# A change to a kernel

A Trainium2 kernel in raw Bass. Each change is traced through the code before it is run; then its result is given, and at the end why.

## The inputs

From the reference program:

~~~python
D_MODEL = 1024
BATCH = 1
SEQ = 512
DEPTH = 2
CHUNK = 64
Q_BLOCK = 128
HEAD_DIM = 64
N_HEADS_DIFF = 4
DIFF_V_DIM = 2 * HEAD_DIM
N_HEADS_SB = 8
N_HEADS_FOX = 8
W_DIFF = N_HEADS_DIFF * DIFF_V_DIM
W_SB = N_HEADS_SB * HEAD_DIM
W_FOX = N_HEADS_FOX * HEAD_DIM
D_MIX = W_DIFF + W_SB + W_FOX
ROT_DIM = HEAD_DIM // 4
ROPE_THETA = 500000.0
NORM_EPS = 1e-6
IN_SPLITS = [W_DIFF, W_DIFF, W_DIFF, W_DIFF,
             W_SB, W_SB, W_SB, W_SB,
             W_FOX, W_FOX, W_FOX, W_FOX,
             N_HEADS_FOX]
D_IN = sum(IN_SPLITS)
DEPTH_2 = 1
D_RNN = 1024
N_LRU_BLOCKS = 16
LRU_BLOCK = D_RNN // N_LRU_BLOCKS
CONV_WIDTH = 4
LRU_C = 8.0
ATTN_GROUPS = ((128, 1), (512, 4), (2048, 16))
N_GROUPS = len(ATTN_GROUPS)
HEADS_PER_GROUP = 4
HEAD_DIM_2 = 128
ATTN_WIDTH = N_GROUPS * HEADS_PER_GROUP * HEAD_DIM_2
ATTN_OUT_WIDTH = HEADS_PER_GROUP * HEAD_DIM_2
ROPE_DIM = HEAD_DIM_2 // 4
N_BRANCHES = 2
D_FF = ((8 * D_MODEL // 3 + 255) // 256) * 256
EPS = 1e-6
def setup_inputs(seed=0):
    out = dict(first_inputs(seed))
    for name, value in second_inputs(seed + 1).items():
        if name != "x":
            out[name + "_2"] = value
    return out
def setup_inputs(seed=0):
    import zlib
    import numpy as np
    out = dict(_drawn_inputs(seed))
    spreads = {}
    factors = {'diff_subln': 2.907,
     'pre_mix_norm_2': 3.445,
     'b_rg_2': 38.574,
     'b_ig_2': 27.355,
     'post_mix_norm_2': 5.13,
     'pre_ffn_norm_2': 12.353,
     'post_ffn_norm_2': 55.121,
     'conv_b_2': 4.478}
    for name, (base, spread) in spreads.items():
        noise = np.random.default_rng([zlib.crc32(name.encode()), seed]).standard_normal(out[name].shape)
        drawn = base * np.exp(spread * noise) if base else spread * noise
        out[name] = __import__('jax').numpy.asarray(drawn.astype(out[name].dtype))
    for name, factor in factors.items():
        out[name] = (out[name] * factor).astype(out[name].dtype)
    return out
~~~

## The kernel

This version passes the check below. Parts that the changes do not touch are left out, as marked.

~~~python
import math
import numpy as np
import concourse.bass as bass
from concourse import mybir
S, D, P = 512, 1024, 128
TT, DC = S // P, D // P
DEPTH, HD = 2, 64
KINDS = ("diff", "sb", "fox")
ROT1, ROT2 = 16, 32
H2, G2 = 4, 3
D_FF = 2816
FC = D_FF // P
# ... lines 13 to 15 left out
COLS = 512
# ... lines 17 to 23 left out
def plan():
    groups, steps, blocks = [], [], []
    def dense(tag, rows, orient, **more):
        g = dict(tag=tag, n=rows // BC, orient=orient, index=len(groups), first=len(blocks), **more)
# ... lines 28 to 32 left out
        out.append(("drain", len(groups) - 1))
# ... lines 34 to 49 left out
    def tile_by_tile(dense_steps):
        *rest, one, two, drain = dense_steps
        return rest + [blk[:4] + ((j,),) for j in range(4) for blk in (one, two)] + [drain]
    def attention(l, kind):
        return [("att", l, kind, n, part) for n in range(ATT_STEPS[kind]) for part in range(2)]
    def project(tag, l, ki, m=0):
        turn = KINDS[ki] == "diff" and tag == "qk"
        out = dense(tag, DC, "tok" if turn or tag == "v" else "feat", l=l, kind=KINDS[ki], ki=ki, m=m)
        return out + ([("rope", len(groups) - 1)] if turn else [])
    def output(l, ki):
        return [st for m in range(2) for st in dense("o", 4, "tok", l=l, kind=KINDS[ki], ki=ki, m=m)]
    for l in range(DEPTH):
# ... lines 62 to 67 left out
        for ki, kind in enumerate(KINDS):
# ... lines 69 to 75 left out
            else:
                parts = [(project("qk", l, 2, 1), 15), (project("g", l, 2), done)]
                *ahead, block, drain = output(l, 1)
                left = [block, drain]
# ... lines 80 to 88 left out
    steps += dense("xr", DC, "feat", m=0)
    lru = [("lru", part, c) for part in ("decide", "decay", "scale", "scan") for c in range(DC)]
    parts = [(dense("xr", DC, "feat", m=1), DC // 2), (dense("gr", DC, "feat", m=0, which=0), DC),
             (dense("gr", DC, "feat", m=1, which=0), 2 * DC), (dense("gate", DC, "feat", m=0, which=0), 3 * DC + 3),
             (dense("gate", DC, "feat", m=1, which=0), 3 * DC + 6)]
    first_mix = dense("mix", DC, "feat", m=0, which=0)
    steps += weave(parts + [(first_mix[:2], len(lru))], lru) + first_mix[2:]
    steps += dense("mix", DC, "feat", m=1, which=0)
    steps.append(("angles",))
    for g in range(G2):
        for tag in ("q2", "k2"):
            steps += dense(tag, DC, "tok", g=g)
            steps += [("rope", len(groups) - 1)]
        steps += dense("v2", DC, "tok", g=g)
    steps += attention(2, "dil")
    for m in range(2):
        steps += dense("gate", DC, "feat", m=m, which=1)
    for m in range(2):
        steps += dense("mix", 4, "feat", m=m, which=1)
        steps.append(("mixsplit", m))
    steps += dense("o2", DC, "tok", m=0) + tile_by_tile(dense("o2", DC, "tok", m=1))
    steps.append(("post", 2))
    steps.append(("norm", 3))
    for m in range(FC // 2):
        steps += dense("ffn", DC, "feat", m=m)
    steps += dense("down", FC, "tok", m=0) + tile_by_tile(dense("down", FC, "tok", m=1))
    steps.append(("post", 3))
    late, pending = [], None
    for st in steps:
# ... lines 118 to 123 left out
        elif pending is not None and st[0] == "block" and st[4][-1] == 3:
# ... lines 125 to 127 left out
    used, full, use = [0] * 8, [0] * 8, {}
    maps = 0
    def take(key, bank, signal=True):
        use[key] = (bank, used[bank], full[bank] + 1 if signal else None)
        used[bank] += 1
        full[bank] += 1 if signal else 0
# ... lines 134 to 137 left out
    for st in steps:
        if st[0] == "drain":
            g = groups[st[1]]
            for j in range(4):
                take(("dense", st[1], j), j, signal=j < 3)
# ... lines 143 to 159 left out
        elif st[0] == "att":
# ... lines 161 to 194 left out
            if kind == "fox" and factors_at(n, part) is not None:
# ... lines 196 to 225 left out
def build(nc, x, wstream, w_ff, f_bias, lam_vec, subln, gains, post_gains, masks, ident_in, sel_in, rope1, positions,
# ... lines 227 to 230 left out
    def at(name, shape, dt, offset=None):
        size = int(np.prod(shape[1:])) * mybir.dt.size(dt)
        if offset is None:
            offset = cursor[0]
            cursor[0] += (size + 63) // 64 * 64
        return nc.alloc_sbuf_tensor_at(name, list(shape), dt, offset=offset)
    x_res = at("x_res", [P, TT, D], f32)
    vhl = at("vhl", [P, TT, 8, 2, HD], f32r, cursor[0] - TT * D * 4)
    mix = x_res[:, :, :].rearrange("p t (a s) -> p (t a) s", s=S)
    act_at = cursor[0]
    act_hl = at("act_hl", [P, DC, 2, S], f32r)
    y_ffn = at("y_ffn", [P, TT, D], f32, act_at)
# ... lines 243 to 246 left out
    probs = at("probs", [P, 10, S], f32)
    pt_hl = at("pt_hl", [P, 2, TT + 1, S], f32r, probs_at + 4 * S * 4)
    tok_tmp = probs[:, 0:4, :]
    sig = probs[:, 0:8, :]
    ff_in, ff_log = probs[0:8, 4, :], probs[0:8, 5, :]
    probs_t = probs[:, 6:9, :]
# ... lines 253 to 259 left out
    y_acc = at("y_acc", [P, TT, D], f32)
# ... lines 261 to 292 left out
    g_post = at("g_post", [P, D], f32)
# ... lines 294 to 305 left out
    wg = probs[:, 0:4, :].rearrange("p a (b n) -> p (a b) n", n=P)
    bg = at("bg", [P, 2, DC], f32)
    lam8 = at("lam8", [P, 3, DC], f32)
    stat = at("stat", [P, 64], f32)
# ... lines 310 to 315 left out
    bank = [nc.alloc_psum_tensor(f"bank{i}", [P, S], f32) for i in range(8)]
# ... lines 317 to 320 left out
    s_first = nc.alloc_semaphore("first")
    s_dve_step = nc.alloc_semaphore("dve_step")
    s_act_step = nc.alloc_semaphore("act_step")
# ... lines 324 to 338 left out
    s_x_new = nc.alloc_semaphore("x_new")
    s_h_scale = nc.alloc_semaphore("h_scale")
# ... lines 341 to 355 left out
    s_am_done = nc.alloc_semaphore("am_done")
    s_mult_done = nc.alloc_semaphore("mult_done")
    s_lru_val = nc.alloc_semaphore("lru_val")
    s_lru_high = nc.alloc_semaphore("lru_high")
    s_lru_low = nc.alloc_semaphore("lru_low")
    s_lam_log = nc.alloc_semaphore("lam_log")
    s_lam8_ready = nc.alloc_semaphore("lam8_ready")
    s_ang_ready = nc.alloc_semaphore("ang_ready")
    s_sin_done = nc.alloc_semaphore("sin_done")
    s_mix_high = nc.alloc_semaphore("mix_high")
    s_mix_low = nc.alloc_semaphore("mix_low")
    s_hid_val = nc.alloc_semaphore("hid_val")
    s_hid_high = nc.alloc_semaphore("hid_high")
    s_hid_low = nc.alloc_semaphore("hid_low")
# ... lines 370 to 375 stand in the diff
    bank_free = [nc.alloc_semaphore(f"bank_free{i}") for i in range(8)]
    def full(key):
        return bank_full[USE[key][0]], USE[key][2]
    def drained(key):
        return bank_free[USE[key][0]], USE[key][1] + 1
    def earlier(key):
        return bank_free[USE[key][0]], USE[key][1]
    def tile_full(g, j):
        if j < 3:
            return full(("dense", g, j))
        return s_block_used, GROUPS[g]["first"] + GROUPS[g]["n"]
    def bank_of(key):
        return bank[USE[key][0]]
    def freed(key):
        return bank_free[USE[key][0]]
# ... lines 391 to 394 left out
    def group_drained(g):
        return [drained(("dense", g["index"], j)) for j in range(4)]
    def group_turned(g):
        return [drained(("rope", g["index"], j)) for j in range(4)]
    def geometry(kind, a, i):
        first = max(i - 1, 0) if kind == "dil" and a == 0 else 0
        return first, i + 1 - first
# ... lines 402 to 418 left out
        both = vhl[:, j].rearrange("p (q a) h d -> p q (a h) d", a=2)
# ... lines 420 to 434 left out
    LAST = [group("o", l=l, ki=len(KINDS) - 1, m=1)["index"] for l in range(DEPTH)]
    LAST += [group("o2", m=1)["index"], group("down", m=1)["index"]]
    AFTER_NORM = {("qk", 0, 0, 0): 0, ("qk", 1, 0, 0): 1, ("xr", 0, 0, 0): 2, ("ffn", 0, 0, 0): 3}
    def values_before(gi):
        n = 0
        for st in STEPS:
            if st == ("drain", gi):
# ... lines 442 to 455 left out
    def o_end(l, kind):
# ... lines 457 to 459 left out
        return g["first"] + g["n"]
# ... lines 461 to 481 left out
    def whole(t):
        return t if isinstance(t, bass.AP) else t[tuple(slice(None) for _ in t.shape)]
    with nc.Block() as block:
        @block.sync
        def _(sp):
            for t in range(TT):
                sp.dma_start(x_res[:, t, :], x.rearrange("b (t p) d -> p (b t) d", p=P)[:, t, :]).then_inc(x_in[t], 16)
                if t == 0:
                    for dst, src in FIRST:
                        sp.dma_start(whole(dst), whole(src)).then_inc(s_first, 16)
            for b in range(RING):
                if b == 2:
                    for dst, src in CONSTS:
                        sp.dma_start(whole(dst), whole(src)).then_inc(s_consts, 16)
                sp.dma_start(w_raw[:, b, :], wstream[b]).then_inc(loaded[b], 16)
            def q_twice(g):
                for j in (0, 2):
                    p = 2 * g["m"] + j // 2
                    sp.wait_ge(s_qk_high, MARKS["qk_high", (g["index"], j)])
                    for a in range(2):
                        own, other = slice(a * HD, (a + 1) * HD), slice((1 - a) * HD, (2 - a) * HD)
                        sp.dma_start(q_dup[other, p, a, :].bitcast(f32), q_dup[own, p, a, :].bitcast(f32))\
                            .then_inc(s_q_twice[g["m"]], 16)
            twice = {g["first"] + g["n"] - 1 + (1 if g["kind"] == "diff" else 0): g for g in GROUPS if g["tag"] == "qk"}
            for b in range(RING, NB):
                sp.wait_ge(s_block_used, b - RING + 1)
                sp.dma_start(w_raw[:, b % RING, :], wstream[b]).then_inc(loaded[b % RING], 16)
# ... lines 509 to 517 stand in the diff
                pool.wait_ge(s_high_done, b + 1)
                nc.gpsimd.tensor_tensor(
                    w_hl[:, slot, 1].rearrange("p c n -> p (c n)"), w_raw[:, slot, :],
                    w_hl[:, slot, 0].rearrange("p c n -> p (c n)").bitcast(f32),
                    ALU.subtract).then_inc(s_low_done, 1)
            with pool.Fori(0, NB // RING) as turn:
                for slot in range(RING):
                    low(turn * RING + slot, slot)
            for b in range(NB // RING * RING, NB):
                low(b, b % RING)
        @block.tensor
        def _(pe):
            def three(out_ap, hi, lo, feat, start, stop):
                (wh, wl), (ah, al) = hi, lo
                if feat:
# ... lines 533 to 538 left out
            def product(b, gi, k, tiles):
                g = GROUPS[gi]
                A, w = operand(g), w_hl[:, b % RING]
                if tiles[0] == 0:
# ... lines 543 to 545 left out
                    if g["tag"] == "mix":
                        if g["which"] == 0:
                            pe.wait_ge(s_lru_low, last)
                        else:
                            pe.wait_ge(*drained(("Y", 2, "dil", last - 1)))
# ... lines 551 to 554 left out
                if tiles[0] == 0 and (g["tag"], g.get("l", 0), g.get("ki", 0), g.get("m", 0)) in AFTER_NORM:
                    for c in range(k * BC, (k + 1) * BC):
                        pe.wait_ge(*drained(("norm", AFTER_NORM[g["tag"], g.get("l", 0), g.get("ki", 0), g.get("m", 0)], c)))
                if tiles[0] == 0:
                    pe.wait_ge(s_low_done, b + 1)
                for j in tiles:
                    if k == 0:
                        if earlier(("dense", gi, j))[1] > 0:
                            pe.wait_ge(*earlier(("dense", gi, j)))
                    js = slice(j * P, (j + 1) * P)
                    for cc in range(BC):
                        c, feat = k * BC + cc, g["orient"] == "feat"
                        ws, as_ = (js, slice(None)) if feat else (slice(None), js)
                        mm = three(bank[j][:, :], (w[:, 0, cc, ws], w[:, 1, cc, ws]),
                                   (A[:, c, 0, as_], A[:, c, 1, as_]), feat,
                                   start=(c == 0), stop=(c == g["n"] * BC - 1))
                    if k == g["n"] - 1 and j < 3:
                        mm.then_inc(filled(("dense", gi, j)), 1)
                if tiles[-1] == 3:
                    mm.then_inc(s_block_used, 1)
            def keep_busy(done, n):
                pe.wait_ge(*drained(done))
                for _ in range(n):
                    pe.matmul(bank[0][:, :], mask_b[:, len(MASKS), :], mask_b[:, 0:4, :].rearrange("p a n -> p (a n)"),
                              start=True, stop=True)
            def norm_turn(i, part):
                if i > 0 and part == 0:
                    keep_busy(("dense", LAST[i - 1], 0), 10)
# ... lines 583 to 585 left out
                for t in range(TT):
                    if part == 0 and i > 0 and t > 0:
                        keep_busy(("dense", LAST[i - 1], 0), 5)
                    if part == 0:
                        pe.wait_ge(s_h_rows, i * TT + t + 1)
                    for c in NORM_CHUNKS[part]:
                        tr = pe.matmul(bank_of(("norm", i, c))[:, t * P:(t + 1) * P], x_res[:, t, c * P:(c + 1) * P],
# ... lines 593 to 595 left out
                if i > 0 and part == 0:
                    keep_busy(("dense", LAST[i - 1], 0), 4)
# ... lines 598 to 618 left out
            def scores(l, kind, n):
                p, i = n // 4, row_tile(kind, n)
                for a in unit_maps(kind):
                    first, nb = geometry(kind, a, i)
# ... lines 623 to 625 left out
                    rows, keys = slice(i * P, (i + 1) * P), slice(first * P, (first + nb) * P)
# ... lines 627 to 634 left out
                    masked = [kb for kb in range(first, first + nb) if mask_of(kind, a, i, kb)]
                    for kb in masked:
                        cols = slice((kb - first) * P, (kb - first + 1) * P)
                        mm = pe.matmul(to[:, cols], mask_b[:, len(MASKS), :],
# ... lines 639 to 641 left out
            def turn(l, kind, n, a):
# ... lines 643 to 646 left out
                pe.wait_ge(*drained(("S", l, kind, n, 1 if kind == "diff" else a)))
                for kb in range(nb):
                    tr = pe.transpose(to[:, kb * P:(kb + 1) * P],
                                      probs[:, p_slot(kind, n, a), kb * P:(kb + 1) * P], ident[:, :])
                tr.then_inc(filled(("T", l, kind, n, a)), 1)
            def values(l, kind, n):
# ... lines 653 to 656 left out
                for a in value_maps(kind):
                    first, nb = geometry(kind, a, i)
                    pe.wait_ge(*drained(("T", l, kind, n, a)))
                    slot = USE["map", l, kind, n, a] % 3
                    for kb in range(nb):
                        keys = slice(kb * P, (kb + 1) * P)
                        v, at_ = (v2, (a * H2 + p) * P) if kind == "dil" else (vv, p * P)
                        mm = pe.matmul(to[:, 0:P], probs_t[:, slot, keys], v[:, first + kb, at_:at_ + P],
# ... lines 665 to 667 left out
            def pair_values(l, kind, p, a):
                if earlier(("O", l, kind, p, a))[1] > 0:
                    pe.wait_ge(*earlier(("O", l, kind, p, a)))
                pe.wait_ge(*drained(("T", l, kind, 4 * p + 3, a)))
                for kb in range(TT):
                    to = bank[BO][:, kb * P:S].rearrange("p (i q) -> p i q", q=P)
# ... lines 674 to 687 left out
            def heads_turn(l, kind, p):
# ... lines 689 to 691 left out
                pe.wait_ge(*drained(("O", l, kind, 4 * p + 3)))
# ... lines 693 to 706 left out
            for st in STEPS:
# ... lines 708 to 720 left out
                elif st[0] == "att":
                    _, l, kind, n, part = st
                    if part == 0:
# ... lines 724 to 738 left out
                        if kind == "fox" and factors_at(n, part) is not None:
                            row_factors(l, kind, factors_at(n, part))
                    else:
# ... lines 742 to 747 left out
                        if kind == "fox" and factors_at(n, part) is not None:
                            row_factors(l, kind, factors_at(n, part))
                        if n in HEADS_AT[kind] and kind in ("diff", "dil"):
                            heads_turn(l, kind, HEADS_AT[kind].index(n))
        @block.scalar
        def _(act):
            step = [0]
            def link(ins):
                step[0] += 1
                ins.then_inc(s_act_step, 1)
                act.wait_ge(s_act_step, step[0])
            def high(b):
                if b >= NB:
                    return
                act.wait_ge(loaded[b % RING], 16 * (b // RING + 1))
# ... lines 763 to 770 stand in the diff
                return nc.scalar.activation(stat[:, at_ + 8 + t:at_ + 9 + t], stat[:, at_ + 4 + t:at_ + 5 + t],
                                            ACT.Exp, scale=-0.5)
            def norm_row(i, t):
                if i == 0:
# ... lines 775 to 781 stand in the diff
                    act.wait_ge(s_setup, 1)
                    for t in range(TT):
                        norm_row(0, t)
                    act.wait_ge(s_first, 16 * len(FIRST))
                act.dma_start(g_post[:, :], post_gains[i:i + 1, :].partition_broadcast(P)).then_inc(s_gain_in, 16)
                if i > 0:
                    act.wait_ge(s_block_used, norm_blocks(i))
            def norm_high(i, part):
                for c in NORM_CHUNKS[part]:
                    act.wait_ge(*full(("norm", i, c)))
                    nc.scalar.activation(act_hl[:, c, 0, :], bank_of(("norm", i, c))[:, :], ACT.Copy,
                                         scale=g_pre[:, i, c:c + 1]).then_inc(s_norm_high, 1)
            def forget(l):
                act.wait_ge(*full(("ff", l)))
                nc.scalar.activation(ff_log, bank_of(("ff", l))[32:40, :], ACT.Copy).then_inc(s_ff_low, 1)
                act.wait_ge(*drained(("ff", l)))
# ... lines 798 to 802 left out
            def drain(gi):
# ... lines 804 to 817 left out
                for j in range(4):
                    act.wait_ge(*tile_full(gi, j))
                    ps = bank[j]
                    done = freed(("dense", gi, j))
# ... lines 822 to 846 left out
                    elif tag == "ffn" and j < 2:
# ... lines 848 to 850 left out
                        nc.scalar.activation(probs[:, j, :], ps[:, :], ACT.Silu).then_inc(done, 1)
                    elif tag == "ffn":
                        n = 2 * g["m"] + j - 2
                        act.wait_ge(s_hid_val, n + 1)
                        nc.scalar.activation(hid_hl[:, n, 0, :], probs[:, j, :], ACT.Copy).then_inc(s_hid_high, 1)
                if tag == "g":
                    act.preload_act_table_set("sigmoid_and_others" if g["kind"] == "sb" else "natural_log_exp_and_others")
            def qk_high(g, j, ps):
                p, heads_ = 2 * g["m"] + j // 2, (slice(0, HD), slice(HD, P))
# ... lines 860 to 868 left out
            def rope(gi):
                g = GROUPS[gi]
                for j in range(4):
# ... lines 872 to 878 left out
                    nc.scalar.activation(dst[:, g["g"] * H2 + j, :], ps[:, :], ACT.Copy, scale=scale)\
                        .then_inc(freed(("rope", gi, j)), 1)
            def soften(l, kind, n):
# ... lines 882 to 884 left out
                for a in unit_maps(kind):
                    _, nb = geometry(kind, a, row_tile(kind, n))
                    row = probs[:, p_slot(kind, n, a), 0:nb * P]
# ... lines 888 to 897 left out
                    nc.scalar.activation(ps if in_bank else row, ps, ACT.Exp, bias=nmax[:, par, b:b + 1],
                                         accum_out=sums[:, par, a:a + 1])\
                        .then_inc(s_soft if in_bank else freed(("S", l, kind, n, a)), 1)
            def turned(l, kind, n, a):
# ... lines 902 to 919 left out
                nc.scalar.activation(probs_t[:, m % 3, 0:nb * P], ps, ACT.Copy).then_inc(freed(("T", l, kind, n, a)), 1)
            def row_rms(l, n):
                act.wait_ge(s_pv_done, USE["map", l, "diff", n, 0] + 1)
                link(nc.scalar.activation(y_sq[:, :], bank[BO][:, 0:P], ACT.Square, accum_out=stat[:, 16:17]))
                link(nc.scalar.activation(stat[:, 17:18], stat[:, 16:17], ACT.Ln, bias=eps[:, 0:1], scale=1.0 / P))
                nc.scalar.activation(stat[:, 18 + n % 2:19 + n % 2], stat[:, 17:18], ACT.Exp, scale=-0.5)\
                    .then_inc(s_rms, 1)
            def y_half(l, kind, p, a):
# ... lines 928 to 930 left out
                rows, other = (slice(a * HD, (a + 1) * HD) for a in (a, 1 - a))
                nc.scalar.activation(raw_of(kind)[rows, p, 1, :], bank[BO][other, :], ACT.Copy).then_inc(s_y_half, 1)
            def heads(l, kind, p):
                if kind == "dil":
                    act.wait_ge(*full(("Y", l, kind, p)))
                    ps = bank_of(("Y", l, kind, p))
                    src = ps[:, :]
                else:
                    if kind == "diff":
                        act.wait_ge(*drained(("Y", l, kind, p)))
                    else:
                        act.wait_ge(s_gated, MARKS["gated", (l, kind, p)])
                    src = y_tmp[:, :]
                if p == 0 and kind in ("diff", "dil") and (l, kind) != (0, KINDS[0]):
                    act.wait_ge(s_block_used, o_end(l, kind))
                nc.scalar.activation(y_of(kind)[:, p, 0, :], src, ACT.Copy).then_inc(s_y_high, 1)
            def lru(part, c):
                if part == "decide":
# ... lines 949 to 953 left out
                    nc.scalar.activation(xpad[:, c, PAD:], bank_of(("r", c))[:, :], ACT.Sigmoid,
                                         bias=bg[:, 0, c:c + 1]).then_inc(freed(("r", c)), 1)
# ... lines 956 to 958 left out
                    nc.scalar.activation(probs[:, 4 + c % 2, :], bank_of(("i", c))[:, :], ACT.Sigmoid,
                                         bias=bg[:, 1, c:c + 1]).then_inc(freed(("i", c)), 1)
                elif part == "decay":
                    act.wait_ge(*drained(("r", c)))
# ... lines 963 to 967 left out
                elif part == "scale":
                    act.wait_ge(s_am_done, c + 1)
                    nc.scalar.activation(lru_am[:, c, 1, :], lru_am[:, c, 1, :], ACT.Sqrt, scale=-1.0)\
                        .then_inc(s_mult_done, 1)
                else:
                    act.wait_ge(s_lru_val, c + 1)
                    nc.scalar.activation(lru_hl[:, c, 0, :], gelu[:, c, :], ACT.Copy).then_inc(s_lru_high, 1)
            def first_half(i):
                y = y_ffn if i == 3 else y_acc
                if i == 2:
                    act.wait_ge(s_mix_low, DC)
                    act.dma_start(x_res[:, :, :], x_spill).then_inc(s_x_back, 16)
                for t in range(TT):
                    act.wait_ge(*drained(("dense", LAST[i] - 1, t)))
# ... lines 982 to 994 stand in the diff
                    norm_row(i + 1, TT - 1)
            for st in STEPS:
                if st[0] == "block":
                    if st[4][0] == 0:
                        high(st[1] + 2)
                elif st[0] == "drain":
                    drain(st[1])
                    if st[1] + 1 in LAST:
                        first_half(LAST.index(st[1] + 1))
                elif st[0] == "norm":
                    norm(st[1])
                elif st[0] == "normturn":
                    if st[1:] == (0, 0):
                        high(0)
# ... lines 1009 to 1040 left out
                elif st[0] == "spill":
                    act.dma_start(x_spill, x_res[:, :, :]).then_inc(s_spilled, 16)
                    if st[1] == 2:
                        act.dma_start(wg, w_gates).then_inc(s_wg_in, 16)
                elif st[0] == "xback":
                    act.wait_ge(s_pv_done, USE["map", st[1], "fox", 3, 1] + 1)
                    src = x_spill if st[1] else x.rearrange("b (t p) d -> p (b t) d", p=P)
                    act.dma_start(x_res[:, :, :], src).then_inc(s_x_back, 16)
# ... lines 1049 to 1053 left out
                elif st[0] == "mixsplit":
                    for c in range(4 * st[1], 4 * st[1] + 4):
                        act.wait_ge(*drained(("dense", group("mix", m=st[1], which=1)["index"], c % 4)))
# ... lines 1057 to 1060 left out
        def _(dve):
            step = [0]
            def link(ins):
                step[0] += 1
                ins.then_inc(s_dve_step, 1)
                dve.wait_ge(s_dve_step, step[0])
# ... lines 1067 to 1074 left out
            def setup_constants():
                dve.wait_ge(s_consts, 16 * len(CONSTS))
                link(nc.vector.tensor_copy(sel_r[:, :], sel[:, :]))
                for l in range(DEPTH):
                    link(nc.vector.tensor_scalar(sub_g[:, l:l + 1], sub_g[:, l:l + 1], 1.0 - LAM_INIT[l], None, ALU.mult))
                for a, rows in enumerate((slice(HD, P), slice(0, HD))):
                    link(nc.vector.memset(q_low[rows, :, a, :].bitcast(f32), 0.0))
            def norm_row(i, t):
                dve.wait_ge(s_h_scale, i * TT + t + 1)
                nc.vector.tensor_scalar(diag[:, t, :], ident[:, :], stat[:, 8 + t:9 + t], None, ALU.mult)\
# ... lines 1085 to 1090 left out
            def norm_low(i, part):
                for c in NORM_CHUNKS[part]:
                    dve.wait_ge(s_norm_high, i * DC + c + 1)
                    nc.vector.scalar_tensor_tensor(
                        out=act_hl[:, c, 1, :], in0=bank[4 + c % 4][:, :], scalar=g_pre[:, i, c:c + 1],
                        in1=act_hl[:, c, 0, :].bitcast(f32), op0=ALU.mult, op1=ALU.subtract)\
                        .then_inc(freed(("norm", i, c)), 1)
            def forget_weights(l):
# ... lines 1099 to 1102 left out
                link(nc.vector.tensor_tensor(prod, lv[:, l, 0::2, :], lv[:, l, 1::2, :], ALU.mult))
                nc.vector.tensor_reduce(lam[:, 0:2], prod, AX.X, ALU.add).then_inc(s_lam_dots, 1)
            def forget(l):
                dve.wait_ge(s_ff_low, l + 1)
                ps = bank_of(("ff", l))
                nc.vector.scalar_tensor_tensor(out=ff_in, in0=ps[0:8, :], scalar=fb[0:8, l:l + 1], in1=ff_log,
                                               op0=ALU.add, op1=ALU.add).then_inc(freed(("ff", l)), 1)
                dve.wait_ge(s_lam_exp, l + 1)
                link(nc.vector.tensor_tensor(lam[:, 5:6], lam[:, 3:4], lam[:, 2:3], ALU.subtract))
                link(nc.vector.tensor_scalar(lam[:, 4:5], lam[:, 5:6], -LAM_INIT[l], None, ALU.add))
                dve.wait_ge(s_ff_log, l + 1)
                dve.wait_ge(*drained(("ff", l)))
                link(nc.vector.scalar_tensor_tensor(out=ff_in, in0=ff_in, scalar=0.0, in1=ff_log,
                                                    op0=ALU.min, op1=ALU.subtract))
                link(nc.vector.tensor_tensor_scan(ckf[0:8, :], ones[0:8, 0:1].broadcast_to([8, S]), ff_in,
                                                  0.0, ALU.mult, ALU.subtract))
# ... lines 1119 to 1122 left out
            def drain(gi, tiles=range(4)):
                g = GROUPS[gi]
                tag = g["tag"]
                if tag == "qk" and g["orient"] == "feat":
                    for j in range(4):
                        qk_low(g, j, ("dense", gi, j))
                    return
                if tag == "v" and g["kind"] != "diff":
                    for j in range(4):
                        dve.wait_ge(s_v_high, MARKS["v_high", (gi, j)])
                        nc.vector.tensor_tensor(v_parts(j, False), bank[j][:, :].rearrange("p (q a d) -> p q a d", a=2, d=HD),
                                                v_parts(j, True).bitcast(f32), ALU.subtract)\
                            .then_inc(freed(("dense", gi, j)), 1)
# ... lines 1136 to 1138 left out
                for j in tiles:
                    if tag == "ffn" and j < 2:
                        continue
                    dve.wait_ge(*tile_full(gi, j))
                    ps = bank[j]
                    done = freed(("dense", gi, j))
                    if tag == "o":
                        dst = y_acc[:, j, g["m"] * COLS:(g["m"] + 1) * COLS]
                        if g["ki"] == 0:
                            nc.vector.tensor_copy(dst, ps[:, :]).then_inc(done, 1)
                        else:
                            dve.wait_ge(*drained(("dense", group("o", l=g["l"], ki=g["ki"] - 1, m=g["m"])["index"], j)))
                            nc.vector.tensor_tensor(dst, ps[:, :], dst, ALU.add).then_inc(done, 1)
                    elif tag == "o2":
                        nc.vector.tensor_copy(y_acc[:, j, g["m"] * COLS:(g["m"] + 1) * COLS], ps[:, :]).then_inc(done, 1)
                    elif tag == "down":
                        nc.vector.tensor_copy(y_ffn[:, j, g["m"] * COLS:(g["m"] + 1) * COLS], ps[:, :]).then_inc(done, 1)
                    elif tag == "mix":
                        gates = group("gate", m=g["m"], which=g["which"])["index"]
                        dve.wait_ge(*drained(("dense", gates, j)))
                        dst = mix[:, 4 * g["m"] + j, :]
                        if g["which"] == 0:
                            nc.vector.tensor_tensor(dst, ps[:, :], dst, ALU.mult).then_inc(done, 1)
                        else:
                            link(nc.vector.tensor_tensor(y_tmp[:, :], ps[:, :], sig[:, 4 * g["m"] + j, :], ALU.mult))
                            nc.vector.tensor_tensor(dst, dst, y_tmp[:, :], ALU.add).then_inc(done, 1)
                            dve.wait_ge(*drained(("dense", gi, j)))
                    elif tag == "ffn":
                        n = 2 * g["m"] + j - 2
                        dve.wait_ge(*drained(("dense", gi, j - 2)))
                        if n - 1 > 0:
                            dve.wait_ge(s_hid_low, n - 1)
                        link(nc.vector.tensor_tensor(probs[:, j, :], ps[:, :], probs[:, j - 2, :], ALU.mult))
                        dve.sem_inc(s_hid_val, 1)
                        dve.sem_inc(done, 1)
                        dve.wait_ge(s_hid_high, n + 1)
                        nc.vector.tensor_tensor(hid_hl[:, n, 1, :], probs[:, j, :], hid_hl[:, n, 0, :].bitcast(f32),
                                                ALU.subtract).then_inc(s_hid_low, 1)
            def qk_low(g, j, key):
                p, heads_ = 2 * g["m"] + j // 2, (slice(0, HD), slice(HD, P))
                dve.wait_ge(s_qk_high, MARKS["qk_high", (g["index"], j)])
                ps = bank_of(key)
                for a, rows in enumerate(heads_):
                    if j % 2 == 0:
                        ins = nc.vector.scalar_tensor_tensor(
                            out=q_low[rows, p, a, :], in0=ps[rows, :], scalar=HD ** -0.5,
                            in1=q_dup[rows, p, a, :].bitcast(f32), op0=ALU.mult, op1=ALU.subtract)
# ... lines 1186 to 1188 left out
                ins.then_inc(freed(key), 1)
# ... lines 1190 to 1193 left out
            def rope(gi, nth):
                g = GROUPS[gi]
                for t in range(TT):
                    dve.wait_ge(*drained(("dense", gi, t)))
# ... lines 1198 to 1200 left out
                nh, half = COLS // F, table.shape[3]
                rows = tok_tmp.rearrange("p t (h f) -> p t h f", f=F)
                r1, r2 = rows[:, :, :, 0:half], rows[:, :, :, half:2 * half]
                c = table[:, 0].unsqueeze(2).broadcast_to([P, TT, nh, half])
                s = table[:, 1].unsqueeze(2).broadcast_to([P, TT, nh, half])
                tmp = y_tok[:, 0:2, :, :].rearrange("p a t f -> p (a t f)").rearrange(
                    "p (k t h f) -> p k t h f", k=4, t=TT, h=nh)
                link(nc.vector.tensor_tensor(tmp[:, 0], r1, c, ALU.mult))
                link(nc.vector.tensor_tensor(tmp[:, 1], r2, s, ALU.mult))
                link(nc.vector.tensor_tensor(tmp[:, 2], r2, c, ALU.mult))
                link(nc.vector.tensor_tensor(tmp[:, 3], r1, s, ALU.mult))
                link(nc.vector.tensor_tensor(r1, tmp[:, 0], tmp[:, 1], ALU.subtract))
                nc.vector.tensor_tensor(r2, tmp[:, 2], tmp[:, 3], ALU.add).then_inc(s_roped, 1)
                dve.wait_ge(s_roped, nth)
            def stick(l, kind, n, a):
                _, nb = geometry(kind, a, row_tile(kind, n))
                row = probs[:, p_slot(kind, n, a), 0:nb * P - 1]
# ... lines 1218 to 1220 left out
                link(nc.vector.tensor_tensor_scan(back, back, zero[:, 0:1].broadcast_to([P, nb * P]), 1.0, ALU.mult, ALU.add))
                nc.vector.tensor_tensor(row, ps[:, 1:nb * P], row, ALU.mult).then_inc(freed(("S", l, kind, n, a)), 1)
            def maxima(l, kind, n):
                par = n % 2
                for a in unit_maps(kind):
# ... lines 1226 to 1228 left out
                    if kind == "dil":
                        link(nc.vector.tensor_reduce(stat[:, 32 + a:33 + a], ps[:, 0:nb * P], AX.X, ALU.max))
# ... lines 1231 to 1233 left out
                if kind == "dil":
                    nc.vector.tensor_reduce(nmax[:, par, 0:1], stat[:, 32:35], AX.X, ALU.max, negate=True)\
                        .then_inc(s_rows_max, 1)
            def inverses(l, kind, n):
                par = n % 2
                if kind == "diff":
                    dve.wait_ge(*drained(("S", l, kind, n, 0)))
                    dve.wait_ge(s_soft, MARKS["soft", (l, kind, n, 1)])
                else:
                    for a in unit_maps(kind):
                        dve.wait_ge(*drained(("S", l, kind, n, a)))
                if kind == "dil":
                    link(nc.vector.tensor_reduce(stat[:, 36:37], sums[:, par, 0:3], AX.X, ALU.add))
                    link(nc.vector.reciprocal(rinv[:, n % 4, 0:1], stat[:, 36:37]))
# ... lines 1248 to 1252 left out
                if kind == "diff":
                    _, nb = geometry(kind, 0, row_tile(kind, n))
                    r0, r1 = probs[:, p_slot(kind, n, 0), 0:nb * P], bank_of(("S", l, kind, n, 1))[:, 0:nb * P]
                    link(nc.vector.tensor_tensor(rinv[:, n % 4, 1:2], rinv[:, n % 4, 1:2], lam[:, 4:5], ALU.mult))
                    link(nc.vector.tensor_scalar(r0, r0, rinv[:, n % 4, 0:1], None, ALU.mult))
                    nc.vector.scalar_tensor_tensor(out=r0, in0=r1, scalar=rinv[:, n % 4, 1:2], in1=r0,
                                                   op0=ALU.mult, op1=ALU.add).then_inc(freed(("S", l, kind, n, 1)), 1)
            def turned(l, kind, n, a):
                _, nb = geometry(kind, a, row_tile(kind, n))
                ps = bank_of(("T", l, kind, n, a))[:, 0:nb * P]
                done = freed(("T", l, kind, n, a))
# ... lines 1264 to 1274 left out
            def outputs(l, kind, n):
# ... lines 1276 to 1278 left out
                o = bank[BO]
                done = freed(("O", l, kind, n))
                if kind == "diff":
                    dve.wait_ge(s_rms, MARKS["rms", (l, kind, n)])
                    nc.vector.tensor_scalar(dst, o[:, 0:P], stat[:, 18 + n % 2:19 + n % 2], None, ALU.mult).then_inc(done, 1)
                    return
                nc.vector.tensor_scalar(dst, o[:, 0:P], rinv[:, n % 4, 0:1], None, ALU.mult).then_inc(done, 1)
            def y_whole(l, kind, p, a):
                rows = slice(a * HD, (a + 1) * HD)
                dve.wait_ge(s_y_half, MARKS["y_half", (l, kind, p, a)])
                raw = raw_of(kind)[rows, p, 1, :]
                link(nc.vector.tensor_tensor(raw, bank[BO][rows, :], raw, ALU.add))
                dve.sem_inc(freed(("O", l, kind, p, a)), 1)
# ... lines 1292 to 1294 left out
            def y_divided(l, kind, p):
                dve.wait_ge(*full(("R", l, kind, p)))
                raw = raw_of(kind)[:, p, 1, :]
                link(nc.vector.tensor_tensor(raw, bank_of(("R", l, kind, p))[:, :], raw, ALU.mult))
                dve.sem_inc(freed(("R", l, kind, p)), 1)
            def gated(l, kind, p):
# ... lines 1301 to 1303 left out
                nc.vector.tensor_tensor(y_tmp[:, :], raw_of(kind)[:, p, 1, :], gate[:, p, :], ALU.mult).then_inc(s_gated, 1)
            def heads_low(l, kind, p):
                if kind == "diff":
                    dve.wait_ge(*drained(("Y", l, kind, p)))
# ... lines 1308 to 1313 left out
            def heads(l, kind, p):
# ... lines 1315 to 1319 left out
                if kind == "dil":
                    dve.wait_ge(s_y_high, MARKS["y_high", (l, kind, p)])
                    nc.vector.tensor_tensor(y_hl[:, p, 1, :], ps[:, :], y_hl[:, p, 0, :].bitcast(f32), ALU.subtract)\
                        .then_inc(freed(("Y", l, kind, p)), 1)
# ... lines 1324 to 1327 left out
                nc.vector.scalar_tensor_tensor(out=y_tmp[:, :], in0=ps[:, :], scalar=sub_g[:, l:l + 1], in1=gate[:, p, :],
                                               op0=ALU.mult, op1=ALU.mult).then_inc(freed(("Y", l, kind, p)), 1)
            def convolve(c):
# ... lines 1331 to 1334 left out
                link(nc.vector.tensor_scalar(dst, xpad[:, c, 1:1 + S], cw[:, c, 0:1], cb[:, c:c + 1], ALU.mult, ALU.add))
                for j in range(1, 3):
                    link(nc.vector.scalar_tensor_tensor(out=dst, in0=xpad[:, c, 1 + j:1 + j + S], scalar=cw[:, c, j:j + 1],
                                                        in1=dst, op0=ALU.mult, op1=ALU.add))
                nc.vector.scalar_tensor_tensor(out=dst, in0=xpad[:, c, 4:4 + S], scalar=cw[:, c, 3:4], in1=dst,
                                               op0=ALU.mult, op1=ALU.add).then_inc(s_conv_done, 1)
# ... lines 1341 to 1344 left out
            def lru(part, c):
                if part == "decide":
                    if c == 0:
                        dve.wait_ge(s_lam_log, 1)
                        link(nc.vector.tensor_scalar(lam8[:, 2], lam8[:, 0], -1.0, 0.0, ALU.mult, ALU.max))
                        link(nc.vector.tensor_tensor(lam8[:, 2], lam8[:, 2], lam8[:, 1], ALU.add))
                        nc.vector.tensor_scalar(lam8[:, 2], lam8[:, 2], -8.0, None, ALU.mult).then_inc(s_lam8_ready, 1)
# ... lines 1352 to 1357 left out
                    dve.wait_ge(*drained(("i", c)))
                    nc.vector.tensor_tensor(xc[:, c, :], probs[:, 4 + c % 2, :], xc[:, c, :], ALU.mult).then_inc(s_ix_done, 1)
                elif part == "decay":
                    dve.wait_ge(s_exp_done, c + 1)
                    link(nc.vector.tensor_tensor(probs_t[:, 0, :], lru_am[:, c, 0, :], lru_am[:, c, 0, :], ALU.mult))
                    nc.vector.scalar_tensor_tensor(out=lru_am[:, c, 1, :], in0=probs_t[:, 0, :], scalar=1.0,
                                                   in1=lru_am[:, c, 1, :], op0=ALU.add, op1=ALU.mult).then_inc(s_am_done, 1)
                    dve.wait_ge(s_am_done, c + 1)
                elif part == "scan":
# ... lines 1367 to 1373 left out
                    link(nc.vector.tensor_tensor(xc[:, c, :], lru_am[:, c, 1, :], xc[:, c, :], ALU.mult))
                    link(nc.vector.tensor_tensor_scan(xpad[:, c, PAD:], lru_am[:, c, 0, :], xc[:, c, :], 0.0, ALU.mult, ALU.add))
                    nc.vector.tensor_tensor(gelu[:, c, :], xpad[:, c, PAD:], gelu[:, c, :], ALU.mult).then_inc(s_lru_val, 1)
# ... lines 1377 to 1381 left out
            def angles():
                link(nc.vector.tensor_copy(posf[:, :], posi[:, :]))
                hf = ROT2 // 2
                link(nc.vector.tensor_tensor(ang[:, :, :], posf[:, :].unsqueeze(2).broadcast_to([P, TT, hf]),
                                             invf[:, :].unsqueeze(1).broadcast_to([P, TT, hf]), ALU.mult))
                big = 1.5 * 2.0 ** 23
                hi, mid = 6.28125, 0.00193500518798828125
                low = 2 * math.pi - hi - mid
                for s, (off, add) in enumerate(((0.25, math.pi / 2), (0.0, 0.0))):
                    link(nc.vector.tensor_scalar(turns[:, s], ang[:, :, :], 1 / (2 * math.pi), off, ALU.mult, ALU.add))
                    link(nc.vector.tensor_scalar(turns[:, s], turns[:, s], big, None, ALU.add))
                    link(nc.vector.tensor_scalar(turns[:, s], turns[:, s], -big, None, ALU.add))
                    link(nc.vector.scalar_tensor_tensor(out=red[:, s], in0=turns[:, s], scalar=-hi, in1=ang[:, :, :],
                                                        op0=ALU.mult, op1=ALU.add))
                    for part in (mid, low):
                        link(nc.vector.scalar_tensor_tensor(out=red[:, s], in0=turns[:, s], scalar=-part, in1=red[:, s],
                                                            op0=ALU.mult, op1=ALU.add))
                    link(nc.vector.tensor_scalar(red[:, s], red[:, s], add, None, ALU.add))
                PI = 3.1415925
# ... lines 1401 to 1417 stand in the diff
                    norm_row(i + 1, TT - 1)
            setup()
            ropes = 0
            for st in STEPS:
                if st[0] == "drain":
                    if st[1] not in LAST:
                        drain(st[1])
                elif st[0] == "norm":
                    norm(st[1])
                elif st[0] == "normturn":
                    norm_low(*st[1:])
                    if st[1:] == (0, 1):
                        setup_constants()
                    if st[1] < DEPTH and st[2] == 1:
# ... lines 1432 to 1439 left out
                elif st[0] == "att":
                    _, l, kind, n, part = st
                    if part == 0:
# ... lines 1443 to 1445 left out
                        if kind == "fox" and factors_at(n - 1, 0) is not None:
# ... lines 1447 to 1458 left out
                    else:
# ... lines 1460 to 1464 left out
                        if kind == "fox" and factors_at(n, part) is not None:
# ... lines 1466 to 1489 left out
def kernel(**inputs):
# ... lines 1491 to 1495 left out
    def by_chunk(v):
        v = v.reshape(v.shape[:-1] + (-1, P))
        return np.ascontiguousarray(np.moveaxis(v, -1, 0))
    def columns(g):
# ... lines 1500 to 1510 left out
        if tag in ("q2", "k2", "v2"):
            at = 2 * D + G2 * COLS * ("q2", "k2", "v2").index(tag) + COLS * g["g"]
            return w2[:, at:at + COLS]
        if tag == "ffn":
            h = slice(g["m"] * COLS // 2, (g["m"] + 1) * COLS // 2)
            return np.concatenate([a["w_ffn_gate_2"][0][:, h], a["w_ffn_up_2"][0][:, h]], axis=1)
        c = slice(g["m"] * COLS, (g["m"] + 1) * COLS)
        if tag == "xr":
            return w2[:, c]
        if tag == "gr":
            return w2[:, D:2 * D][:, c]
        if tag == "gate":
            at = 2 * D + 3 * G2 * COLS + D * g["which"]
            return w2[:, at:at + D][:, c]
# ... lines 1525 to 1573 left out
    for name, v in given.items():
        given[name] = v = np.ascontiguousarray(v)
        args[name] = nc.dram_tensor(name, v.shape, mybir.dt.from_np(v.dtype), kind="ExternalInput").ap()
    args["x_spill"] = nc.dram_tensor("x_spill", (P, TT, D), mybir.dt.float32, kind="Internal").ap()
    args["out"] = nc.dram_tensor("out", (1, S, D), mybir.dt.float32, kind="ExternalOutput").ap()
    build(nc, **args)
    return run_bass_kernel_spmd(nc, [given], core_ids=[0]).results[0]["out"]
~~~

## The check

Each version is built for the chip and then run in the instruction-level simulator with its race detector on. The run must end, and the outputs must be finite and agree with the reference within bounds. A version can fail by a data race, a semaphore race, a deadlock, NaN or inf, wrong values, a read of memory that it has not written, or a refusal by the build. The simulator fills memory that was never written with NaN and refuses most reads of bytes that still belong to an earlier tile.

## Change 1, to the kernel above

~~~diff
--- before.py
+++ after.py
@@ -370,6 +370,7 @@
     s_x_back = nc.alloc_semaphore("x_back")
     s_stored = nc.alloc_semaphore("stored")
     s_y_scale = nc.alloc_semaphore("y_scale")
+    s_half_squares = nc.alloc_semaphore("half_squares")
     s_setup = nc.alloc_semaphore("setup")
     loaded = [nc.alloc_semaphore(f"loaded{i}") for i in range(RING)]
     bank_full = [nc.alloc_semaphore(f"bank_full{i}") for i in range(8)]
@@ -509,9 +510,12 @@
                 if b - RING in twice:
                     q_twice(twice[b - RING])
             for t in range(TT):
-                sp.wait_ge(s_x_new, 3 * TT + t + 1)
-                sp.dma_start(out.rearrange("b (t p) d -> p (b t) d", p=P)[:, t, :], x_res[:, t, :]).then_inc(s_stored, 16)
-            sp.wait_ge(s_stored, 16 * TT)
+                for m in range(2):
+                    sp.wait_ge(s_x_new, 3 * TT + 2 * t + m + 1)
+                    cols = slice(m * D // 2, (m + 1) * D // 2)
+                    sp.dma_start(out.rearrange("b (t p) d -> p (b t) d", p=P)[:, t, cols], x_res[:, t, cols])\
+                        .then_inc(s_stored, 16)
+            sp.wait_ge(s_stored, 2 * 16 * TT)
         @block.gpsimd
         def _(pool):
             def low(b, slot):
@@ -763,8 +767,7 @@
                 nc.scalar.activation(w_hl[:, b % RING, 0].rearrange("p c n -> p (c n)"), w_raw[:, b % RING, :],
                                      ACT.Copy).then_inc(s_high_done, 1)
             def row_scale(src, t, at_, first=None):
-                lo = 0 if first is None else D // 2
-                link(nc.scalar.activation(probs[:, 0:2, :].rearrange("p a s -> p (a s)")[:, lo:D], src[:, t, lo:D],
+                link(nc.scalar.activation(probs[:, 0:2, :].rearrange("p a s -> p (a s)")[:, 0:src.shape[-1]], src,
                                           ACT.Square, accum_out=stat[:, at_ + t:at_ + t + 1]))
                 link(nc.scalar.activation(stat[:, at_ + 4 + t:at_ + 5 + t], stat[:, at_ + t:at_ + t + 1], ACT.Ln,
                                           bias=eps[:, 0:1] if first is None else first, scale=1.0 / D))
@@ -775,7 +778,7 @@
                     act.wait_ge(x_in[t], 16)
                 else:
                     act.wait_ge(s_x_new, (i - 1) * TT + t + 1)
-                row_scale(x_res, t, 0).then_inc(s_h_scale, 1)
+                row_scale(x_res[:, t, :], t, 0).then_inc(s_h_scale, 1)
             def norm(i):
                 if i == 0:
                     act.preload_act_table_set("natural_log_exp_and_others")
@@ -982,13 +985,18 @@
                     link(nc.scalar.activation(probs[:, 0, :], y[:, t, 0:D // 2], ACT.Square,
                                               accum_out=stat[:, 40 + t:41 + t]))
                 link(nc.scalar.activation(stat[:, 44:48], stat[:, 40:44], ACT.Identity, bias=eps[:, 0:1], scale=1.0 / D))
+                act.sem_inc(s_half_squares, 1)
             def post(i):
-                y = y_ffn if i == 3 else y_acc
                 if i >= 2:
                     act.preload_act_table_set("natural_log_exp_and_others")
                 for t in range(TT):
-                    act.wait_ge(*drained(("dense", LAST[i], t)))
-                    row_scale(y, t, 20, stat[:, 44 + t:45 + t]).then_inc(s_y_scale, 1)
+                    if i >= 2:
+                        act.wait_ge(*tile_full(LAST[i], t))
+                        half = bank[t][:, :]
+                    else:
+                        act.wait_ge(*drained(("dense", LAST[i], t)))
+                        half = y_acc[:, t, D // 2:D]
+                    row_scale(half, t, 20, stat[:, 44 + t:45 + t]).then_inc(s_y_scale, 1)
                     if i < 3 and t > 0:
                         norm_row(i + 1, t - 1)
                 if i < 3:
@@ -1401,17 +1409,39 @@
                 nc.vector.tensor_scalar(red[:, :, :, :], red[:, :, :, :], PI, -PI, ALU.min, ALU.max).then_inc(s_ang_ready, 1)
             def post(i):
                 y = y_ffn if i == 3 else y_acc
+                one, two = slice(0, D // 2), slice(D // 2, D)
                 dve.wait_ge(s_gain_in, 16 * (i + 1))
+                dve.wait_ge(s_half_squares, i + 1)
+                for t in range(TT):
+                    link(nc.vector.tensor_tensor(y[:, t, one], y[:, t, one], g_post[:, one], ALU.mult))
+                def with_gain(t):
+                    if i >= 2:
+                        dve.wait_ge(*tile_full(LAST[i], t))
+                        link(nc.vector.tensor_tensor(y[:, t, two], bank[t][:, :], g_post[:, two], ALU.mult))
+                    else:
+                        drain(LAST[i], range(t, t + 1))
+                        dve.wait_ge(*drained(("dense", LAST[i], t)))
+                        link(nc.vector.tensor_tensor(probs[:, 2 + t % 2, :], y[:, t, two], g_post[:, two], ALU.mult))
+                def scaled(t, cols, src):
+                    return nc.vector.scalar_tensor_tensor(out=x_res[:, t, cols], in0=src, scalar=stat[:, 28 + t:29 + t],
+                                                          in1=x_res[:, t, cols], op0=ALU.mult, op1=ALU.add)
+                with_gain(0)
                 if i < 3:
                     dve.wait_ge(s_x_back, 16 * (i + 1))
-                drain(LAST[i], range(1))
                 for t in range(TT):
                     if t + 1 < TT:
-                        drain(LAST[i], range(t + 1, t + 2))
+                        with_gain(t + 1)
                     dve.wait_ge(s_y_scale, i * TT + t + 1)
-                    link(nc.vector.scalar_tensor_tensor(out=y[:, t, :], in0=y[:, t, :], scalar=stat[:, 28 + t:29 + t],
-                                                        in1=g_post[:, :], op0=ALU.mult, op1=ALU.mult))
-                    nc.vector.tensor_tensor(x_res[:, t, :], x_res[:, t, :], y[:, t, :], ALU.add).then_inc(s_x_new, 1)
+                    if i >= 2:
+                        dve.sem_inc(freed(("dense", LAST[i], t)), 1)
+                    if i == 2:
+                        scaled(t, slice(0, D), y[:, t, :]).then_inc(s_x_new, 1)
+                    elif i == 3:
+                        scaled(t, one, y[:, t, one]).then_inc(s_x_new, 1)
+                        scaled(t, two, y[:, t, two]).then_inc(s_x_new, 1)
+                    else:
+                        link(scaled(t, one, y[:, t, one]))
+                        scaled(t, two, probs[:, 2 + t % 2, :]).then_inc(s_x_new, 1)
                     if i < 3 and t > 0:
                         norm_row(i + 1, t - 1)
                 if i < 3:
~~~

### Trace

1. Hunks in order.
 - A new semaphore `s_half_squares`.
 - The SP store loop goes from 4 DMAs to 8 half-row DMAs, waiting on `s_x_new` at `3 * TT + 2 * t + m + 1`.
 - `row_scale` takes a ready operand `src` instead of a tensor and `lo`; its scratch is `probs[:, 0:2]`, cut to `src.shape[-1]`.
 - `norm_row` passes `x_res[:, t, :]`.
 - `first_half` ends with `act.sem_inc(s_half_squares, 1)`.
 - ScalarE `post`: for i >= 2 it reads `bank[t][:, :]` after `tile_full`; otherwise it reads `y_acc[:, t, D // 2:D]`.
 - VectorE `post`: gains are multiplied in early, the second half comes from `bank[t]` for i >= 2 and from `y` via `probs[:, 2 + t % 2]` for i < 2, and the freeing increment is a separate `sem_inc`.

2. Arithmetic. The old form was x + (y * scale) * gain. The new one first forms y * gain, then `scaled` gives (y * gain) * scale + x. The sum of squares must use y before the gain. ScalarE reads the second half from `bank[t]` (i >= 2) or `y_acc` (i < 2); neither is overwritten with the gained value in that range, since i < 2 puts the gained second half in `probs` and i >= 2 puts it in `y`. The bias `stat[:, 44 + t]` holds half-sum / D + eps and the scale is 1 / D, so the logarithm gets the full mean plus eps. The values agree.

3. Is the first half of y gained before ScalarE has squared it? `first_half` links all four Square instructions and the Identity, then does `sem_inc`, so the increment follows completion. VectorE does `dve.wait_ge(s_half_squares, i + 1)` before the first multiply on `y[:, t, one]`. `first_half` runs once per entry of `LAST`, so the counts are 1, 2, 3, 4. ScalarE itself waited on `drained(("dense", LAST[i] - 1, t))`, so the writes of that half are complete as well. The wait closes it.

4. Store counts. Posts 0 to 2 increment `s_x_new` 4 times each: 12. Post 3 increments twice per row: 13 and 14 for t = 0, 17 and 18 for t = 2, 19 and 20 for t = 3. SP waits 12 + 2t + m + 1: 13, 14, ..., 20. The increments come from VectorE in order, first half before second. The final wait is 2 * 16 * 4 = 128 for 8 DMAs. `norm_row` waits at most 12, inside the old range. All agree.

5. Scratch `probs[:, 2 + t % 2]` for i < 2. At t = 0 slots 2 and 3 are filled by `with_gain(0)` and `with_gain(1)`; at t = 1 `with_gain(2)` rewrites slot 2 after `scaled(0, two)` read it. Is that rewrite ordered? Between them stand `drain(LAST[i], range(2, 3))` and a wait on its `drained` value; the drain was issued behind the read on the strict FIFO of VectorE, and completes before the rewrite starts. ScalarE's scratch in this phase is at most `probs[:, 0:2]`, 1024 elements, so it does not reach slot 2. The last attention readers of slots 2 and 3, those of fox, are on TensorE ahead of the `LAST` group's matmuls, which the drain waits for. No overlap remains.

6. Freeing for i >= 2. `dve.sem_inc(freed(("dense", LAST[i], t)), 1)` comes after `s_y_scale` reaches i * 4 + t + 1, which ScalarE raises after a linked Square on `bank[t]`, and after the linked multiply of `with_gain(t)`. So `keep_busy`, waiting on `drained(("dense", LAST[2], 0))`, cannot write bank 0 before both readers finish. No cycle appears: ScalarE now waits on TensorE's `tile_full`, not on VectorE's drain, and its next `norm_row(3, t - 1)` waits only on a row VectorE finishes once `s_y_scale` for that row has come.

7. Operands. Each VectorE instruction has at most one PSUM input: `bank[t]` with `g_post` in SBUF. ScalarE reads fp32 PSUM and writes SBUF. `scaled` takes one per-partition scalar and two SBUF tensors, all starting at partition 0. The operands are legal. `g_post` is reloaded in `norm(i + 1)` after ScalarE's wait for all four rows of `s_x_new`, which follow every VectorE read of it.

8. Two readers of one bank for i >= 2. ScalarE:
 `act.wait_ge(*tile_full(LAST[i], t))`, then a Square over `bank[t][:, :]`.
 VectorE:
 `dve.wait_ge(*tile_full(LAST[i], t))`, then `tensor_tensor(y[:, t, two], bank[t][:, :], g_post[:, two], ALU.mult)`.
 Does anything order the two? For t = 0 both wait on the same count of `bank_full[0]`. VectorE's other waits are `s_gain_in` and `s_half_squares`, both raised before ScalarE reaches its Square. The `s_y_scale` wait for row 0 stands after `with_gain(0)` and even after `with_gain(1)`. ScalarE has no wait on VectorE before the Square of row 0. So both instructions can start when tile 0 is filled, on all 128 partitions of bank 0. The freeing order of step 6 protects against TensorE only.

9. Later trips. At t = 1 VectorE issues `with_gain(1)` before waiting on row 0's scale, so bank 1 is read by VectorE with only `tile_full` behind it, while ScalarE's row 1 Square also has only `tile_full` and its own linked row 0 work. At t = 3 tile 3 is full when `s_block_used` reaches `first + n`; VectorE runs `with_gain(3)` in trip 2 before row 2's scale. ScalarE's row 3 Square waits on `norm_row(3, 1)`, a VectorE result of trip 1, in post 2 only. That orders nothing against `with_gain(3)`. The same holds in post 3.

10. Is a read against a read harmless? The Trainium skill's page "PSUM — Partial Sum Buffer" says no: ScalarE read with VectorE read on the same bank and quadrant raises `PSUM_COLLISION`, colliding readers mostly get wrong data, and the hardware does not arbitrate. The printed passing lines put a semaphore between the engines in the comparable places: `norm_low` waits on `s_norm_high`, `qk_low` on `s_qk_high`, and the value split on `s_v_high`. Those waits also carry data, so they do not by themselves show what the detector does with two reads.

11. Weighing. Counts, scratch, operands, freeing and arithmetic all hold. The fault left is the unordered pair in posts 2 and 3, on all four banks: ScalarE's Square and VectorE's gain multiply on `bank[t]`, started by the same fill. It is first met at tile 0 of post 2 and is expected to be reported as a PSUM bank conflict. The doubt is whether two reads are reported; if they are not, the version should pass.

Verdict before the run: it fails with a data race (chance of passing: 36 in 100).

### Result

The version failed with a data race.

~~~text
PsumBankConflict: PSUM bank conflict (core 0): Activation READ(bank0) and the earlier DVE READ(bank0) both use PSUM bank 0, partitions 0-31, and nothing orders them: the earlier instruction is DVE instruction #1283 and engine Activation is only synchronized with DVE instructions through #1278.
Prior Instruction I-17521 : DVE TensorTensor wait:S[bank_full0]>=75 out=[dt.float32@y_acc_61_set+512:[[4096, 128], [1, 512]]] in=[dt.float32@bank0_set:[[512, 128], [1, 512]], dt.float32@g_post_92_set+512:[[1024, 128], [1, 512]]] op=AluOpType.mult  update:S[dve_step]++1
Current Instruction I-14144 : ACT Activation wait:S[bank_full0]>=75 out=[dt.float32@probs_55_set:[[5120, 128], [1, 512]], dt.float32@stat_107_set+20:[[64, 128], [1, 1]]] in=[dt.float32@bank0_set:[[512, 128], [1, 512]], 0, 1, 0] func=ActivationFunctionType.Square  update:S[act_step]++1
~~~

## Trying a fix

Step 8 found this fault: I-17521 is VectorE's `with_gain(0)` in post 2, I-14144 ScalarE's Square, both behind `bank_full0>=75`; Activation knows DVE through #1278, not #1283. VectorE must wait for `s_y_scale` of the same row, covering posts 2 and 3, all four banks.

~~~diff
--- before.py
+++ after.py
@@ -1418,4 +1418,5 @@
                     if i >= 2:
                         dve.wait_ge(*tile_full(LAST[i], t))
+                        dve.wait_ge(s_y_scale, i * TT + t + 1)
                         link(nc.vector.tensor_tensor(y[:, t, two], bank[t][:, :], g_post[:, two], ALU.mult))
                     else:
~~~

The exponential that raises `s_y_scale` follows the linked Square, so VectorE reads `bank[t]` only afterwards. The new risk is a cycle: `with_gain(t + 1)` needs ScalarE's row t + 1, which in post 2 comes after `norm_row(3, t - 1)`; that needs `s_x_new` of row t - 1, raised one trip earlier. No cycle appears. What remains is a hidden fault in post 3, such as its back-to-back increments of `s_x_new`; passing is likely. Chance of passing: 87 in 100.

The patched version passed the check.

The patched version passed, so the reads are ordered and no second fault shows in the check; it was not run on a chip. The patch cures the fault. Its wait also takes in row t's `Ln` and `Exp`, which the bank does not need, and it gives up the overlap of VectorE's multiply with ScalarE's work on that row. Since `with_gain(t + 1)` stands before `scaled` of row t, row t's sum in posts 2 and 3 now also waits for the scale of row t + 1. In the printed lines of the change, only posts 2 and 3 let both engines read one bank. The pass tests no hunk alone.

## Why change 1 failed

The Trainium skill's page "PSUM — Partial Sum Buffer" decides the case: on trn2 a ScalarE read and a VectorE read of one bank and quadrant at once collide, giving an error status and mostly wrong data. Before the change, in the printed lines, only VectorE's `drain` read the bank of the `LAST` group; ScalarE waited on `drained` and squared the copy in SBUF. A chip run would be harmed whenever the two reads overlap.

The trace in hindsight. Step 8 decided it, and step 9 extended it to the tiles that the message does not show. Two statements of step 8 are too strong. ScalarE does wait on VectorE before the Square of row 0, in `first_half` on `drained(("dense", LAST[i] - 1, t))`; it has no wait on the multiply. `s_gain_in` is raised when a DMA completes, which no printed line of ScalarE waits for. Step 9 also leaves out VectorE's `s_x_back` wait before `with_gain(1)` in post 2, which orders nothing against the Square. Step 5 rests partly on earlier users of `probs` in left-out lines. The doubt of steps 10 and 11 is settled: two reads are reported.

To carry over. When a change lets two different engines access the same PSUM bank and 32-partition quadrant, check that a wait, or a chain of waits, puts one access after the other; a ScalarE read and a VectorE read collide as well.
